# A change to a kernel

A Trainium2 kernel in Tile. Each change is traced through the code before it is run; then its result is given, and at the end why.

## The inputs

From the reference program:

~~~python
D_MODEL = 2048
BATCH = 1
SEQ = 256
DEPTH = 1
GRID_W = 64
MIX_W = D_MODEL
RWKV_W = MIX_W // 2
ATTN_W = MIX_W - RWKV_W
HEAD_DIM = 64
RWKV_HEADS = RWKV_W // HEAD_DIM
ATTN_Q_HEADS = ATTN_W // HEAD_DIM
ATTN_KV_HEADS = 4
KV_GROUPS = ATTN_Q_HEADS // ATTN_KV_HEADS
KV_W = ATTN_KV_HEADS * HEAD_DIM
DECAY_LORA = 96
AAA_LORA = 96
GATE_LORA = 256
GN_EPS = 64e-5
ROPE_THETA = 10000.0
ROPE_AXIS_DIM = HEAD_DIM // 2
Q_BLOCK = 128
NORM_EPS = 1e-6
PEER_HEADS = 8
PEER_KEY_DIM = 256
PEER_HALF = PEER_KEY_DIM // 2
N_KEYS = 128
N_EXPERTS = N_KEYS * N_KEYS
PEER_TOPK = 16
PEER_CHUNK = 128
RWKV_SPLITS = (RWKV_W, 2 * RWKV_W, 3 * RWKV_W,
               3 * RWKV_W + DECAY_LORA, 3 * RWKV_W + 2 * DECAY_LORA,
               3 * RWKV_W + 2 * DECAY_LORA + AAA_LORA, 3 * RWKV_W + 2 * DECAY_LORA + 2 * AAA_LORA)
RWKV_COLS = 3 * RWKV_W + 2 * DECAY_LORA + 2 * AAA_LORA + GATE_LORA
IN_SPLITS = (RWKV_COLS, RWKV_COLS + ATTN_W, RWKV_COLS + ATTN_W + KV_W)
def setup_inputs(seed: int = 0) -> dict:
    key = jax.random.key(seed)
    ks = jax.random.split(key, 32)
    L, D, C = DEPTH, D_MODEL, RWKV_W
    nrm = lambda k, shape, scale: jax.random.normal(k, shape, jnp.float32) * scale
    return {
        "x": nrm(ks[0], (BATCH, SEQ, D), 1.0),
        "w_in": nrm(ks[1], (L, D, IN_COLS), D ** -0.5),
        "mu_prev": jax.random.uniform(ks[2], (L, RWKV_COLS), jnp.float32, 0.0, 0.5),
        "mu_next": jax.random.uniform(ks[3], (L, RWKV_COLS), jnp.float32, 0.0, 0.5),
        "w0": jax.random.uniform(ks[4], (L, 2, C), jnp.float32, -6.0, -1.0),
        "w2": nrm(ks[5], (L, 2, DECAY_LORA, C), 0.5 * DECAY_LORA ** -0.5),
        "a0": nrm(ks[6], (L, 2, C), 0.1),
        "a2": nrm(ks[7], (L, 2, AAA_LORA, C), AAA_LORA ** -0.5),
        "g2": nrm(ks[8], (L, GATE_LORA, C), GATE_LORA ** -0.5),
        "k_k": 0.85 + nrm(ks[9], (L, C), 0.05),
        "k_a": 1.0 + nrm(ks[10], (L, C), 0.05),
        "r_k": nrm(ks[11], (L, RWKV_HEADS, HEAD_DIM), 0.1),
        "lnx_w": 1.0 + nrm(ks[12], (L, C), 0.02),
        "lnx_b": nrm(ks[13], (L, C), 0.01),
        "q_norm_w": 1.0 + nrm(ks[14], (L, HEAD_DIM), 0.02),
        "k_norm_w": 1.0 + nrm(ks[15], (L, HEAD_DIM), 0.02),
        "w_out": nrm(ks[16], (L, MIX_W, D), MIX_W ** -0.5),
        "norm1_w": 1.0 + nrm(ks[17], (L, D), 0.02),
        "norm2_w": 1.0 + nrm(ks[18], (L, D), 0.02),
        "w_pq": nrm(ks[19], (L, D, PEER_HEADS * PEER_KEY_DIM), D ** -0.5),
        "sub_keys": nrm(ks[20], (L, PEER_HEADS, 2, N_KEYS, PEER_HALF), PEER_HALF ** -0.5),
        "u_tab": nrm(ks[21], (L, N_EXPERTS, D), D ** -0.5),
        "v_tab": nrm(ks[22], (L, N_EXPERTS, D), 0.1),
        "normf_w": 1.0 + nrm(ks[23], (D,), 0.02),
    }
def setup_inputs(seed=0):
    import zlib
    import numpy as np
    out = dict(_drawn_inputs(seed))
    spreads = {}
    factors = {'w2': 5.91,
     'a0': 3.881,
     'k_k': 13.094,
     'k_a': 2.672,
     'lnx_w': 32.976,
     'lnx_b': 59.427,
     'q_norm_w': 8.0,
     'k_norm_w': 8.0,
     'norm1_w': 3.825,
     'norm2_w': 34.085,
     'normf_w': 8.29}
    for name, (base, spread) in spreads.items():
        noise = np.random.default_rng([zlib.crc32(name.encode()), seed]).standard_normal(out[name].shape)
        drawn = base * np.exp(spread * noise) if base else spread * noise
        out[name] = __import__('jax').numpy.asarray(drawn.astype(out[name].dtype))
    for name, factor in factors.items():
        out[name] = (out[name] * factor).astype(out[name].dtype)
    return out
~~~

## The kernel

This version passes the check below. Parts that the changes do not touch are left out, as marked.

~~~python
import numpy as np
import concourse.bass as bass
import concourse.tile as tile
from concourse import mybir
F = mybir.dt.float32
R = mybir.dt.float32r
BF = mybir.dt.bfloat16
U32 = mybir.dt.uint32
I32 = mybir.dt.int32
AF = mybir.ActivationFunctionType
OP = mybir.AluOpType
AX = mybir.AxisListType
PSUM = bass.MemoryType.PSUM
DRAM = bass.MemoryType.DRAM
PRM = {}
_o = 0
for _n, _w in (("mp", 30), ("mn", 30), ("w0", 16), ("a0", 16), ("kk", 8), ("ka", 8), ("rk", 8),
# ... lines 18 to 21 left out
CST = {}
_o = 0
for _n, _w in (("ident", 128), ("ones", 128), ("bones", 128), ("ml", 64), ("mr", 64),
               ("md", 32), ("h01", 2), ("carry", 256), ("iota", 128)):
    CST[_n] = (_o, _w)
    _o += _w
NCST = _o
RAWB = 4
# ... lines 30 to 35 stand in the diff
    def put(n, v):
        o, w = CST[n]
        c[:, o:o + w] = v.reshape(128, w)
    p = np.arange(128)
    h, l = p // 64, p % 64
    j = np.arange(64)
    put("ident", np.eye(128))
    put("ones", np.ones((128, 128)))
    put("bones", (h[:, None] == h[None]).astype(float))
    put("ml", (l[:, None] < j[None]).astype(float))
    put("mr", (l[:, None] <= j[None]).astype(float))
    put("md", -(l[:, None] % 32 < np.arange(32)[None]).astype(float))
    put("h01", np.stack([l < 32, l >= 32], 1).astype(float))
    put("carry", np.tile((np.arange(256) % 64 != 0).astype(float), (128, 1)))
    rot = np.zeros((128, 128))
    for q in range(128):
        b = q % 32
        if b < 16:
            rot[q + 16, q] = -1.0
        else:
            rot[q - 16, q] = 1.0
    swp = np.zeros((128, 128))
    swp[p, (p + 64) % 128] = 1.0
# ... lines 59 to 65 left out
    return c, np.concatenate([rot, swp, np.cos(ang), np.sin(ang)], 1).astype(np.float32)
def layout(i):
# ... lines 68 to 102 left out
    l2 = np.concatenate([f("w2")[0], f("a2")[0]], 0).reshape(4, 96, 4, 256)
# ... lines 104 to 112 left out
def body(tc, a, out, dbg={}):
    nc = tc.nc
    V, S, G, T = nc.vector, nc.scalar, nc.gpsimd, nc.tensor
    open_pools = []
    def pool(name, bufs=1, space=None, side=None):
        kw = {k: v for k, v in (("space", space), ("side", side)) if v is not None}
        if space is None or space == PSUM:
            kw["reuse_waits"] = "tile"
        c = tc.tile_pool(name=name, bufs=bufs, **kw)
        p = c.__enter__()
        open_pools.append((p, c))
        return p
# ... lines 125 to 131 left out
    def mm(o, l, r, start=True, stop=True):
        T.matmul(o, l, r, start=start, stop=stop, skip_group_check=True)
    def act(o, i, f=AF.Copy, **kw):
        S.activation(o, i, f, **kw)
    def tt(e, o, x, y, op):
        e.tensor_tensor(o, x, y, op=op)
# ... lines 138 to 141 left out
    C = lambda n: cst[:, CST[n][0]:CST[n][0] + CST[n][1]]
    Pm = lambda n, j=0, w=1: prm[:, PRM[n][0] + j:PRM[n][0] + j + w]
    ident, ones, bones = C("ident"), C("ones"), C("bones")
# ... lines 145 to 148 left out
    hw0 = der[:, 30:46]
    V.tensor_scalar(hw0, Pm("w0", 0, 16), 0.5, None, op0=OP.mult)
    ha0 = der[:, 46:62]
    V.tensor_scalar(ha0, Pm("a0", 0, 16), 0.5, None, op0=OP.mult)
    ka1 = der[:, 62:70]
    V.tensor_scalar(ka1, Pm("ka", 0, 8), -1.0, 1.0, op0=OP.mult, op1=OP.add)
# ... lines 155 to 157 left out
    rstdb = const.tile([128, 256], F)
# ... lines 159 to 167 left out
    def rsqrt(pool_, o, x, n, scale, add, guard=None):
        w = pool_.tile([128, 4, n], F, name=f"rs{n}")
        v, y, q, h = (w[:, j] for j in range(4))
        V.tensor_scalar(v, x, scale, add, op0=OP.mult, op1=OP.add)
        V.tensor_scalar(h.bitcast(I32), v.bitcast(I32), 1, None, op0=OP.logical_shift_right)
# ... lines 173 to 184 left out
    ps = pool("ps", 1, PSUM)
    NB = {"pr": 2, "pt": 1, "pc": 3}
    def bank(tag="pr"):
        return ps.tile([128, 512], F, name=tag, bufs=NB[tag])
    def pj(w=256):
        return pp.tile([128, w], F, name="pj")
    two = lambda p: p.rearrange("p (a b) -> p a b", a=2)
    stp = pool("st2")
    todo, raws, hl = [], {}, {}
    at_ = {"load": 0, "split": 0, "use": 0}
    def load_piece():
        i = at_["load"]
        raws[i] = stp.tile([128, 8, 128], F, name="raw", bufs=RAWB)
        todo[i][0](raws[i])
        at_["load"] += 1
    def split_piece():
        i = at_["split"]
        raw = raws.pop(i)
        H = stp.tile([128, 8, 128], R, name="wH", bufs=AHEAD + 1)
        L = stp.tile([128, 8, 128], R, name="wL", bufs=AHEAD + 1)
        act(H, raw)
        tt(todo[i][2], L, raw, H.bitcast(F), OP.subtract)
        hl[i] = (H, L)
        at_["split"] += 1
    def go():
        i = at_["use"]
        while at_["load"] < min(len(todo), i + AHEAD + RAWB):
            if at_["load"] >= at_["split"] + RAWB:
                split_piece()
            load_piece()
        while at_["split"] < min(len(todo), i + AHEAD + 1):
            split_piece()
        todo[i][1](*hl.pop(i))
        at_["use"] += 1
    def from_rows(src):
        return lambda raw: nc.sync.dma_start(raw, src)
    tasks = []
    def step():
        for t in list(tasks):
            if next(t, StopIteration) is StopIteration:
                tasks.remove(t)
    xp, done, zs, sgl_, tl_ = {}, set(), {}, [], []
# ... lines 227 to 240 stand in the diff
        V.scalar_tensor_tensor(zs[:, 1:], z[:, :-1], Pm("mp", n), zs[:, 1:], op0=OP.mult, op1=OP.add)
        V.scalar_tensor_tensor(zs[:, :-1], z[:, 1:], Pm("mn", n), zs[:, :-1], op0=OP.mult, op1=OP.add)
    def ev_lora(n, p):
        if n == 24:
            tl_.append(wk.tile([128, 4, 256], F, name="tl"))
        t = tl_[0][:, n - 24] if n < 28 else sgl[:, n - 28]
        yield from shift(n, p, t)
# ... lines 248 to 253 stand in the diff
    def ev_unit(n, p):
        nm, u, i = "rkv"[n // 8], n % 8 // 2, n % 2
        if i == 0:
            zs[nm, u] = wk.tile([128, 2, 256], F, name="z" + nm, bufs=2)
# ... lines 258 to 271 stand in the diff
                for b in range(2):
                    s = slice(b * 128, (b + 1) * 128)
# ... lines 274 to 280 stand in the diff
    def out_attn(n):
        def use(H, L):
            p = pj()
            for k in range(8):
                mm3(p, H[:, k], L[:, k], yS[0][:, 8 + k, 0], yS[0][:, 8 + k, 1], k == 0, k == 7)
            tasks.append(add_out([(n, p)]))
        return from_rows(a["wout"][n, :, 8:16, :]), use, V
# ... lines 288 to 296 left out
    def out_scan(m):
        def use(H, L):
            o = []
            for i in range(2):
                p = pj()
                for k in range(4):
                    mm3(p, H[:, 4 * i + k], L[:, 4 * i + k], yS[0][:, k, 0], yS[0][:, k, 1], k == 0, k == 3)
                o.append((2 * m + i, p))
            tasks.append(add_out(o))
        return two_rows(m, 0), use, V
    sqs = {}
    def square_sum(n):
        for b in range(2):
            mm(pss[:, b:b + 1], sqs[n][:, b * 128:(b + 1) * 128], ones[:, 0:1], n + b == 3, n == 15)
    def late(m):
        def use(H, L):
            for i in range(2):
                n = 2 * m + i
                p = bank()[:, :256] if n % 2 else pj()
# ... lines 316 to 337 left out
    def query(n, c):
        def use(H, L):
# ... lines 340 to 363 left out
        w = skp.tile([128, 128], F, name="mr", bufs=2)
# ... lines 365 to 367 left out
    def up(i, j, c, eng):
        def use(H, L):
            if c == 0:
                upp[i, j] = bank() if j else pj(512)
# ... lines 372 to 378 left out
        return from_rows(a["u"][2 * i + j, :, c:c + 8, :]), use, eng
    pd = {}
    def down(g, dc, e0, eng):
        last = g == 15 and dc == 3
        def part(b, e0, H, L):
            aH, aL = aHL[g]
            t = slice(b * 128, (b + 1) * 128)
            for e in range(2):
                mm3(pd[0][b], aH[:, e0 + e, t], aL[:, e0 + e, t], H[:, e], L[:, e], e0 + e == 0, e0 + e == 7)
        def use(H, L):
            H, L = (t.rearrange("p (e a) b -> p e (a b)", e=2) for t in (H, L))
            if e0 == 0:
                pd[0] = [bank("pc") for _ in range(2)]
            if last and e0 == 4:
                pd[1] = H, L
                return
            for b in range(2):
                if last and e0 == 6:
                    part(b, 4, *pd[1])
                part(b, e0, H, L)
                if e0 == 6:
                    o = acc[:, b, dc * 512:(dc + 1) * 512]
                    tt(V, o, pd[0][b], o, OP.add)
# ... lines 402 to 414 stand in the diff
    todo += [out_scan(m) for m in range(8)]
    NO = len(todo)
    todo += [late(m) for m in range(8)]
    todo += [query(n, c) for n in range(16) for c in (0, 8)]
    ups = [(i, j, c) for i in range(64) for j in range(2) for c in (0, 8)]
    eng_of = lambda: V if len(todo) % 3 == 0 else G
    for r, (i, j, c) in enumerate(ups[:4 * NSB]):
        todo.append(up(i, j, c, V if 9 <= r < ROUTE + 68 else G))
    for g in range(16):
        for dc in range(4):
            for e0 in range(0, 8, 2):
                todo.append(down(g, dc, e0, eng_of()))
        for x in ups[4 * NSB + 16 * g:4 * NSB + 16 * g + 16]:
            todo.append(up(*x, eng_of()))
# ... lines 429 to 434 left out
    pro = pool("pro", side="right")
    xrs = [pro.tile([128, 4, 256], F, name=f"xr{c}") for c in range(4)]
    def tokens(c):
        for k in range(4):
            n = 4 * c + k
            act(xS[:, n, 0], xrs[c][:, k], AF.Copy, scale=Pm("n1", n))
            V.scalar_tensor_tensor(xS[:, n, 1], xrs[c][:, k], Pm("n1", n), xS[:, n, 0].bitcast(F),
                                   op0=OP.mult, op1=OP.subtract)
    def squares(c):
        sq = pro.tile([128, 4, 256], F, name="xq", bufs=2)
        act(sq, xrs[c], AF.Square)
# ... lines 446 to 460 stand in the diff
    rstd = const.tile([128, 2, 1], F)
# ... lines 462 to 470 stand in the diff
            mm(pss[:, b:b + 1], sms[c][:, b * 128:(b + 1) * 128], ones[:, 0:1], c + b == 0, c == 3)
    rsqrt(const, rstd[:, :, 0], pss, 2, 1.0 / 2048, 1e-6)
    go()
    psb = bank("pt")[:, :256]
    for b in range(2):
        T.transpose(psb[:, b * 128:(b + 1) * 128], rstd.to_broadcast([128, 2, 128])[:, b], ident)
    act(rstdb, psb)
    step()
# ... lines 479 to 486 stand in the diff
        p = bank(bt)[:, :8].rearrange("p (b i h) -> p b i h", b=2, i=2)
        for b in range(2):
            for i in range(2):
                mm(p[:, b, i], sq[:, i, b * 128:(b + 1) * 128], bones[:, 0:128:64], b + i == 0, True)
        rsqrt(pl, s1, p.rearrange("p b i h -> p (b i h)"), 8, scale, add, guard)
    def headspread(s2, s1, bt="pr"):
        p = two(bank(bt))
        for i in range(2):
            for b in range(2):
                T.transpose(p[:, i, b * 128:(b + 1) * 128],
                            s2[:, 4 * b + 2 * i:4 * b + 2 * i + 2].rearrange("p h n -> p (h n)"), ident)
        return p
    def widen(pl, s1, name, bufs=1):
        s2 = pl.tile([128, 8, 64], F, name=name, bufs=bufs)
        act(s2, s1[:, :, None].to_broadcast([128, 8, 64]))
        return s2
    D2 = [dr.tile([4, 128, 4, 8, 64], F, name=f"D{u}") for u in range(4)]
    DV = [dr.tile([4, 128, 4, 64], F, name=f"V{u}") for u in range(4)]
    own = [slice(0, 64), slice(64, 128)]
    oth = own[::-1]
    Ptp = [wk.tile([128, 4, 65], F, name=f"Pt{i}") for i in range(2)]
    for i in range(2):
        V.memset(Ptp[i][:, :, 0:1], 1.0)
    def rev(t, d):
        return t[:, ::-1] if d else t
    c4 = lambda t: t.rearrange("p (c n) -> p c n", n=64)
    bc4 = lambda n, s: C(n)[s, None, :].to_broadcast([C(n)[s].shape[0], 4, C(n).shape[1]])
    ALL = slice(0, 128)
    tri, pcs, kks, ksums, los = {}, {}, {}, {}, {}
    def heads_of(u):
        if u % 2 == 0:
            k = u // 2
            tri[k] = (ldp.tile([128, 32, 32], F, name="L21", bufs=2), ldp.tile([128, 32, 32], F, name="Ld"))
# ... lines 520 to 526 stand in the diff
        yield
# ... lines 528 to 537 stand in the diff
            while not ((9 + 2 * u,) in done and (u < 2 or ("P", u - 2) in done)):
# ... lines 539 to 633 stand in the diff
                V.scalar_tensor_tensor(ksum[:, i], ksum[:, i], rkh[:, 2 * u + i:2 * u + i + 1], zr[:, i],
                                       op0=OP.mult, op1=OP.mult)
            yield
            p = bank()
            mm(p, bones, ksum)
            tt(V, yb[:, 2 * u:2 * u + 2], two(p), zv, OP.mult)
            done.add(("P", u))
    f32 = lambda t: t.rearrange("p a b -> p (a b)")
    inv = {}
    def inverse(k):
        Ld = tri[k][1]
        tt(V, Ld, Ld, C("md")[:, :, None].to_broadcast([128, 32, 32]), OP.mult)
        yield
        Ts = hole(0, [128, 32, 32])
        V.transpose(f32(Ts), f32(Ld))
        yield
        tm = hole(2, [128, 1024])
        for r in range(1, 31):
            o = tm[:, :(31 - r) * r].rearrange("p (t c) -> p t c", c=r)
            tt(V, o, Ts[:, r + 1:, r:r + 1].to_broadcast([128, 31 - r, r]),
               Ts[:, r:r + 1, :r].to_broadcast([128, 31 - r, r]), OP.mult)
# ... lines 655 to 663 left out
    def merge(k):
        L21 = tri[k][0]
        T1, T2 = inv[k]
        for j, u in enumerate((2 * k, 2 * k + 1)):
            TT = hole(2, [128, 16, 64])
            g = slice(16 * j, 16 * j + 16)
            for x in range(2):
                act(TT[:, :, 32 * x:32 * x + 32], T2[:, :, g].rearrange("p t g -> p g t"), AF.Copy,
                    scale=C("h01")[:, x:x + 1])
            p = bank().rearrange("p (g n) -> p g n", n=32)
            for i in range(16):
                for h in range(2):
                    mm(p[64 * h + 32:64 * h + 64, i], L21[64 * h:64 * h + 32, 16 * j + i],
                       T1[64 * h:64 * h + 32, :, 16 * j + i])
            G1 = hole(4, [128, 16, 32])
            for h in range(2):
                s = slice(64 * h + 32, 64 * h + 64)
                act(G1[s], p[s])
            yield
            p = bank().rearrange("p (g n) -> p g n", n=32)
            for i in range(16):
                for h in range(2):
                    s = slice(64 * h + 32, 64 * h + 64)
                    mm(p[64 * h:64 * h + 32, i], G1[s, i], T2[s, :, 16 * j + i])
            for h in range(2):
                s = slice(64 * h, 64 * h + 32)
                act(TT[s, :, 32:64], p[s])
            for ch in range(4):
                nc.sync.dma_start(D2[u][:, :, ch, 7].rearrange("c p n -> p c n"), TT[:, 4 * ch:4 * ch + 4])
            yield
# ... lines 694 to 745 stand in the diff
                yield
            yield from qk_block(g, Pm("qn"))
            done.add(("qk", g))
    pes, pts, sms_, pys = {}, {}, {}, {}
    def scores(e):
        at2 = pools["at2"]
# ... lines 752 to 763 stand in the diff
        pes[e] = at2.tile([128, 2, 256], F, name="pe", bufs=2)
        for b in range(2):
            act(pes[e][:, b], p[:, b], AF.Exp, scale=0.125, bias=mx[:, b:b + 1],
                accum_out=sms_[g][:, b, hq:hq + 1])
    def turned(e):
        p = two(bank())
        pe = pes.pop(e)
        for sb in range(2):
            for b in range(2):
                T.transpose(p[:, sb, b * 128:(b + 1) * 128], pe[:, b, sb * 128:(sb + 1) * 128], ident)
        pts[e] = pools["at2"].tile([128, 2, 256], F, name="pt", bufs=2)
        act(pts[e], p)
    def values(e):
        g, hq = divmod(e, 4)
        if hq == 0:
            pys[g] = bank("pt").rearrange("p (b a n) -> p b a n", a=4, n=64)
# ... lines 780 to 786 stand in the diff
            V.reciprocal(sms_[g], sms_[g])
# ... lines 788 to 794 stand in the diff
            if e > 1:
                values(e - 2)
            if 0 < e < 17:
                turned(e - 1)
            if e < 16:
                while ("qk", g) not in done:
                    yield
                scores(e)
            yield
    def attended():
        for g in range(4):
            while not (g in yA and yS):
                yield
            y = yA[g].rearrange("p b a n -> p b (a n)")
            p = two(bank())
            for j in range(2):
                for b in range(2):
                    T.transpose(p[:, j, b * 128:(b + 1) * 128], y[:, b, j * 128:(j + 1) * 128], ident)
            s = slice(8 + 2 * g, 10 + 2 * g)
            act(yS[0][:, s, 0], p)
            tt(V, yS[0][:, s, 1], p, yS[0][:, s, 0].bitcast(F), OP.subtract)
            yield
        done.add("A")
    QD = nc.scalar
    heads8 = [(j, ch, h) for j in range(2) for ch in range(4) for h in range(2)]
    p8 = lambda: bank("pc").rearrange("p (j c n) -> p j c n", j=2, c=4)
    def chunk_load(us, c):
        PK = [pools["ck"].tile([128, 4, 8, 64], F, name="PK", bufs=4) for _ in us]
        VV = pools["ck"].tile([128, 2, 4, 2, 64], F, name="VV", bufs=2)
        for j, u in enumerate(us):
            QD.dma_start(PK[j], D2[u][c])
            for h in range(2):
                QD.dma_start(VV[oth[h], j, :, h], DV[u][(c + h) % 4, oth[h]])
        return PK, VV
    def chain(k):
        us, Pc = (2 * k, 2 * k + 1), pcs[k]
        rwc = pools["rwc"]
        heads = heads8
        y = ldp.tile([128, 32, 32], F, name="L21", bufs=2)
        y = y.rearrange("p (j i a) b -> p j i (a b)", j=2, i=2).rearrange("p j i (c n) -> p j i c n", n=64)
        N = None
        nxt = chunk_load(us, 0)
        yield
        for c in range(4):
# ... lines 839 to 848 stand in the diff
                mm(pX[own[h], j, ch], PK[j][r, ch, h], VV[r, j, ch, h])
            X = rwc.tile([128, 2, 4, 64], F, name="X")
            act(X, pX)
            yield
            pY = p8()
            if c:
                for j, ch, h in heads:
                    mm(pY[own[h], j, ch], N[own[h], j, ch], PK[j][own[h], ch, 6], j + ch == 0, False)
            pU = p8()
            for j, ch, h in heads:
                mm(pU[own[h], j, ch], PK[j][own[h], ch, 7], X[own[h], j, ch])
            act(VV[own[0], :, :, 0], pU[own[0]], AF.Copy, scale=-1.0)
            V.tensor_scalar(VV[own[1], :, :, 1], pU[own[1]], -1.0, None, op0=OP.mult)
            yield
            if c < 3:
                pN = p8()
                for j, ch, h in heads:
                    mm(pN[own[h], j, ch], PK[j][:, ch, 4 + h], VV[:, j, ch, h])
                N2 = rwc.tile([128, 2, 4, 64], F, name="N", bufs=2)
                pcb = Pc[:, :, :, c:c + 1].to_broadcast([128, 2, 4, 64])
                if c:
# ... lines 870 to 875 stand in the diff
            if c < 2:
                act(yf, pY[:, :, 0:2])
                act(yw, pY[:, :, 2:4])
            else:
                tt(V, yf, pY[:, :, 0:2], yf, OP.add)
                tt(V, yw, pY[:, :, 2:4], yw, OP.add)
# ... lines 882 to 888 stand in the diff
        done.add(("C", k))
    def epilogue(u, y):
        rwc = pools["rwc"]
        j_ = u % 2
        g2 = rwc.tile([128, 2, 256], F, name=f"g2{j_}")
        nc.sync.dma_start(g2, a["g2"][u])
        p = bank("pc")
        mm(p, bones, y)
        V.scalar_tensor_tensor(y, two(p), -1.0 / 64, y, op0=OP.mult, op1=OP.add)
        q = rwc.tile([128, 2, 256], F, name="N", bufs=2)
        act(q, y, AF.Square)
        yield
        s1 = rwc.tile([128, 8], F, name=f"s1{j_}")
        headsum(rwc, q, s1, 1.0 / 64, 64e-5, bt="pc")
        s2 = widen(rwc, s1, "N", 2)
        yield
        tt(V, y, y, headspread(s2, s1, bt="pc"), OP.mult)
        for i in range(2):
            j = 2 * u + i
            act(y[:, i], y[:, i], AF.Identity, scale=Pm("lw", j), bias=Pm("lb", j))
        p = bank("pc")
        for i in range(2):
            for k in range(2):
                mm(p[:, i * 256:(i + 1) * 256], g2[:, k, i * 128:(i + 1) * 128], sgl[:, k], k == 0, k == 1)
# ... lines 913 to 918 stand in the diff
        act(yS[0][:, s, 0], y)
        tt(V, yS[0][:, s, 1], y, yS[0][:, s, 0].bitcast(F), OP.subtract)
    def chains():
        for k in range(2):
            while not (("M", k) in done and "ck" in pools):
                yield
            yield from chain(k)
    x2T = []
    x2 = lambda n: x2T[n // 4][:, n % 4]
    yS = []
    def reorder():
# ... lines 930 to 936 stand in the diff
            yield
# ... lines 938 to 944 stand in the diff
        if i == NX and not yS:
            yS.append(actp.tile([128, 16, 2, 256], R, name="xy"))
        if NX <= i < NA:
            ok = "A" in done and bool(x2T)
# ... lines 949 to 956 stand in the diff
    close(pools["ck"], pools["rwc"], pools["at2"], at, ldp, yB)
    close(yp)
    accp = pool("accp", side="right")
    hhp = pool("hhp", side="right")
    hh = hhp.tile([128, 16, 2, 256], R, name="hh")
    tk = pool("tk", side="right")
    skp = pool("skp", side="right")
    s2p = pool("s2p", side="right")
    pss = bank("pc")
# ... lines 966 to 968 left out
    for m in range(8):
        go()
# ... lines 971 to 974 left out
    rb2 = const.tile([128, 256], F, name="rstdb")
# ... lines 976 to 978 left out
    def sums(h, b):
        v, w = val[:, b, 2 * h], val[:, b, 2 * h + 1]
        cd = cds[h, b] = tk.tile([128, 80], F, name="cd", bufs=3)
        act(cd[:, 0:16], w, AF.Identity, bias=v[:, 0:1])
        for i in range(1, 8):
            act(cd[:, 8 + 8 * i:16 + 8 * i], w[:, 0:8], AF.Identity, bias=v[:, i:i + 1])
        act(cd[:, 72:80], v[:, 8:16], AF.Identity, bias=w[:, 0:1])
    def second():
        for h, b in list(cds):
            w = tk.tile([128, 80], F, name="mr2", bufs=2)
# ... lines 989 to 1018 left out
    SX.append(actp.tile([128, 16, 2, 256], F, name="xy"))
    def turn(b, c):
# ... lines 1021 to 1030 left out
        V.tensor_reduce(gs, gt, axis=AX.X, op=OP.add)
# ... lines 1032 to 1036 left out
        V.tensor_scalar(row, bx, 3, None, op0=OP.logical_shift_right)
        V.tensor_scalar(col, bx, 7, None, op0=OP.bitwise_and)
        mx, i0, g8 = (tk.tile([128, 128], F, name=n) for n in ("mx", "i0", "g8"))
        act(mx, bx, AF.Relu, bias=shift[:, 0:1])
        act(i0, row, AF.Relu, bias=shift[:, 1:2])
        act(g8, row, AF.Abs, bias=shift[:, 1:2])
        act(g8, g8, AF.Relu, bias=shift[:, 2:3], scale=-8.0)
# ... lines 1044 to 1104 left out
    for _ in parts:
# ... lines 1106 to 1160 left out
        act(fo, fo, AF.Copy, scale=rf)
# ... lines 1162 to 1217 left out
    for g in range(16):
        nxt = ready(g + 1) if g < 15 else iter(())
# ... lines 1220 to 1227 left out
        for _ in nxt:
# ... lines 1229 to 1231 left out
        if g == 10:
            for c in range(4):
                nfb.append(sp[0].tile([128, 512], F, name="S"))
# ... lines 1235 to 1250 left out
~~~

## The check

Each version is built for the chip and then run in the instruction-level simulator with its race detector on. The run must end, and the outputs must be finite and agree with the reference within bounds. A version can fail by a data race, a semaphore race, a deadlock, NaN or inf, wrong values, a read of memory that it has not written, or a refusal by the build. The simulator fills memory that was never written with NaN and refuses most reads of bytes that still belong to an earlier tile. Tile gives a tile its slot at its first write; tiles of one tag take their slots in the order in which the code first writes them, while other ready work may be reordered; a deadlock over slots is found when the kernel is built.

## Change 1, to the kernel above

~~~diff
--- before.py
+++ after.py
@@ -30,6 +30,7 @@
 NSB = 26
 AHEAD = 3
 ROUTE = 21
+IRATE = (3, 4)
 EXPC = float(np.exp(-0.5))
 def constants():
     c = np.zeros((128, NCST), np.float32)
@@ -227,14 +228,14 @@
     def x_block(n, c, evict):
         def use(H, L):
             if c == 0:
-                xp[n] = pj()
+                xp[n] = bank()[:, :256] if n == 24 else pj()
             for k in range(8):
                 mm3(xp[n], H[:, k], L[:, k], xS[:, c + k, 0], xS[:, c + k, 1], c + k == 0, c + k == 15)
             if c:
                 tasks.append(evict(n, xp.pop(n)))
         return from_rows(a["win"][n, :, c:c + 8, :]), use, V
     def shift(n, p, zs):
-        z = wk.tile([128, 256], F, name="z", bufs=2)
+        z = pools.get("at2", wk).tile([128, 256], F, name="z", bufs=2)
         tt(V, z, p, rstdb, OP.mult)
         act(zs, z, AF.Identity, scale=c0[:, n:n + 1])
         yield
@@ -248,6 +249,8 @@
         yield
         if n < 26:
             act(t, t, AF.Tanh)
+        if n == 27:
+            done.add("tl")
         elif n > 27:
             act(t, t, AF.Tanh, scale=0.5)
             G.tensor_scalar(t, t, 0.5, 0.5, op0=OP.mult, op1=OP.add)
@@ -258,14 +261,18 @@
         yield from shift(n, p, zs[nm, u][:, i])
         done.add((n,))
     def ev_attn(n, p):
-        tt(V, zA[:, (n - 30) // 2, n % 2], p, rstdb, OP.mult)
+        g = (n - 30) // 2
+        if g not in zA:
+            zA[g] = (at if g in (0, 4) else pools["at2"]).tile([128, 2, 256], F, name=f"zA{g}")
+        tt(V, zA[g][:, n % 2], p, rstdb, OP.mult)
         done.add((n,))
         yield
-    pv2 = []
+    pv2, vA, zA, pools = [], [], {}, {}
     def v_piece(c):
         def use(H, L):
             if c == 0:
                 pv2.extend(pj() for _ in range(2))
+                vA.append(at.tile([128, 2, 256], F, name="vA"))
             H, L = (t.rearrange("p (a b) n -> p a (b n)", b=2) for t in (H, L))
             for k in range(4):
                 kk_ = 4 * c + k
@@ -274,7 +281,7 @@
                     mm3(pv2[b], xS[:, kk_, 0, s], xS[:, kk_, 1, s], H[:, k], L[:, k], kk_ == 0, kk_ == 15)
             if c == 3:
                 for b in range(2):
-                    act(vA[:, b], pv2[b], AF.Identity, scale=rstd[:, b])
+                    act(vA[0][:, b], pv2[b], AF.Identity, scale=rstd[:, b])
                 done.add("V")
         return (lambda raw: nc.sync.dma_start(raw.rearrange("p (a b) n -> p a (b n)", b=2),
                                               a["wv"][:, 4 * c:4 * c + 4, :])), use, V
@@ -402,13 +409,15 @@
                     if g == 15:
                         finish(b, dc, o)
         return from_rows(a["v"][g, dc, :, e0:e0 + 2].rearrange("p e (a b) -> p (e a) b", a=4)), use, eng
-    blocks = [(n, ev_lora) for n in range(24, 30)]
+    blocks = [(8, ev_unit), (9, ev_unit)] + [(n, ev_lora) for n in range(24, 28)]
     for u in range(4):
-        blocks += [(b + 2 * u + i, ev_unit) for b in (8, 0, 16) for i in range(2)]
+        blocks += [(b + 2 * u + i, ev_unit) for b in (8, 0, 16)[u == 0:] for i in range(2)]
     blocks += [(n, ev_attn) for n in (38, 39, 30, 31)]
     todo += [x_block(n, c, ev) for n, ev in blocks for c in (0, 8)]
     todo += [v_piece(c) for c in range(4)]
+    NQ = len(todo)
     todo += [x_block(n, c, ev_attn) for n in range(32, 38) for c in (0, 8)]
+    todo += [x_block(n, c, ev_lora) for n in (28, 29) for c in (0, 8)]
     NX = len(todo)
     todo += [out_attn(n) for n in range(16)]
     NA = len(todo)
@@ -446,15 +455,16 @@
         sm = pro.tile([128, 256], F, name="xs", bufs=4)
         V.tensor_reduce(sm, sq.rearrange("p k t -> p t k"), axis=AX.X, op=OP.add)
         return sm
-    for c in range(4):
+    nc.sync.dma_start(xrs[0], a["xT"][:, 0:4, :])
+    load_piece()
+    for c in range(1, 4):
         nc.sync.dma_start(xrs[c], a["xT"][:, 4 * c:4 * c + 4, :])
-        if c == 1:
+        if c > 1:
             load_piece()
-    load_piece()
     nc.sync.dma_start(cst, a["cst"])
     tokens(0)
+    split_piece()
     tokens(1)
-    split_piece()
     tokens(2)
     split_piece()
     tokens(3)
@@ -462,9 +472,11 @@
     dr = pool("dr", 1, DRAM)
     wk = pool("wk", 1)
     go()
+    go()
     sms = [squares(0), squares(1)]
     go()
     sms += [squares(2), squares(3)]
+    go()
     pss = bank("pt")[:, 0:2]
     for c in range(4):
         for b in range(2):
@@ -479,8 +491,6 @@
     close(pro)
     ldp = pool("ldp", 1, side="right")
     at = pool("at", side="right")
-    zA = at.tile([128, 5, 2, 256], F, name="zA")
-    vA = at.tile([128, 2, 256], F, name="vA")
     go()
     step()
     def headsum(pl, sq, s1, scale, add, guard=None, bt="pr"):
@@ -520,7 +530,7 @@
             pcs[k] = ldp.tile([128, 2, 4, 4], F, name="Pc", bufs=2)
         zk = zs["k", u]
         kk = kks[u] = wk.tile([128, 2, 256], F, name="kk", bufs=2)
-        kq = wk.tile([128, 2, 256], F, name="kq")
+        kq = ksums[u] = wk.tile([128, 2, 256], F, name="ks", bufs=2)
         for i in range(2):
             act(kk[:, i], zk[:, i], AF.Copy, scale=Pm("kk", 2 * u + i))
         act(kq, kk, AF.Square)
@@ -528,10 +538,10 @@
         s1 = wk.tile([128, 8], F, name="s1")
         headsum(wk, kq, s1, 1.0, 0.0, 1e12)
         yield
-        s2 = widen(wk, s1, "kq")
+        s2 = kq.rearrange("p i t -> p (i t)").rearrange("p (g n) -> p g n", n=64)
+        act(s2, s1[:, :, None].to_broadcast([128, 8, 64]))
         yield
         tt(V, kk, kk, headspread(s2, s1), OP.mult)
-        ksums[u] = wk.tile([128, 2, 256], F, name="ks", bufs=2)
         done.add(("head", u))
     def all_heads():
         for u in range(4):
@@ -539,95 +549,115 @@
                 yield
             yield from heads_of(u)
             yield
-    def operands(u, i):
-        zk, zr, zv = (zs[n, u] for n in "krv")
-        kk, ksum, Pc = kks[u], ksums[u], pcs[u // 2][:, u % 2]
+    def operands(u, i, d):
+        zk, kk, ksum, Pc = zs["k", u], kks[u], ksums[u], pcs[u // 2][:, u % 2]
         L21, Ld = tri[u // 2]
         tl = tl_[0]
         tile_ = lambda shape, n: wk.tile(shape, F, name=f"{n}{i}")
-        for d in range(2):
-            ch = 2 * d + i
-            j = 2 * u + i
-            lo = los[u, d]
-            p = bank()
-            mm(p[:, :256], lo[:, 0, i * 128:(i + 1) * 128], tl[:96, d])
-            mm(p[:, 256:], lo[:, 1, i * 128:(i + 1) * 128], tl[:96, 2 + d])
-            sg, av, a2 = (tile_([128, 256], n) for n in ("sg", "av", "a2"))
-            act(sg, p[:, :256], AF.Tanh, scale=0.5, bias=hw0[:, d * 8 + j:d * 8 + j + 1])
-            act(av, p[:, 256:], AF.Tanh, scale=0.5, bias=ha0[:, d * 8 + j:d * 8 + j + 1])
-            G.tensor_scalar(sg, sg, 0.5, 0.5, op0=OP.mult, op1=OP.add)
-            G.tensor_scalar(av, av, 0.5, 0.5, op0=OP.mult, op1=OP.add)
-            G.tensor_scalar(a2, av, Pm("ka", j), ka1[:, j:j + 1], op0=OP.mult, op1=OP.add)
-            vp = tile_([128, 5, 64], "vp")
-            G.tensor_copy(vp[:, 1:5], c4(rev(zv[:, i], d)))
-            G.tensor_copy(vp[:, 0], c4(rev(zv[:, i], d))[:, 3])
-            yield
-            cs = tile_([128, 256], "cs")
-            V.tensor_tensor_scan(cs, C("carry"), rev(sg, d), 0.0, op0=OP.mult, op1=OP.add)
-            Pt = Ptp[i]
-            iP = tile_([128, 256], "iP")
-            act(Pt[:, :, 1:], c4(cs), AF.Exp, scale=-EXPC)
-            act(iP, cs, AF.Exp, scale=EXPC)
-            act(Pc[:, ch], Pt[:, :, 64])
-            tt(V, av, kk[:, i], av, OP.mult)
-            kd = ksum[:, i] if d == 0 else a2
-            tt(V, kd, zk[:, i], a2, OP.mult)
-            yield
-            AK = tile_([128, 4, 2, 64], "AK")
-            pk = tile_([128, 4, 7, 64], "pk")
+        ch = 2 * d + i
+        j = 2 * u + i
+        lo = los[u, d]
+        p = bank()
+        mm(p[:, :256], lo[:, 0, i * 128:(i + 1) * 128], tl[:96, d])
+        mm(p[:, 256:], lo[:, 1, i * 128:(i + 1) * 128], tl[:96, 2 + d])
+        sg, av, a2 = (tile_([128, 256], n) for n in ("sg", "av", "a2"))
+        act(sg, p[:, :256], AF.Tanh, scale=0.5, bias=hw0[:, d * 8 + j:d * 8 + j + 1])
+        act(av, p[:, 256:], AF.Tanh, scale=0.5, bias=ha0[:, d * 8 + j:d * 8 + j + 1])
+        G.tensor_scalar(sg, sg, 0.5, 0.5, op0=OP.mult, op1=OP.add)
+        G.tensor_scalar(av, av, 0.5, 0.5, op0=OP.mult, op1=OP.add)
+        G.tensor_scalar(a2, av, Pm("ka", j), ka1[:, j:j + 1], op0=OP.mult, op1=OP.add)
+        yield
+        yield
+        cs = tile_([128, 256], "cs")
+        V.tensor_tensor_scan(cs, C("carry"), rev(sg, d), 0.0, op0=OP.mult, op1=OP.add)
+        Pt = Ptp[i]
+        iP = tile_([128, 256], "iP")
+        act(Pt[:, :, 1:], c4(cs), AF.Exp, scale=-EXPC)
+        act(iP, cs, AF.Exp, scale=EXPC)
+        act(Pc[:, ch], Pt[:, :, 64])
+        tt(V, av, kk[:, i], av, OP.mult)
+        kd = ksum[:, i] if d == 0 else a2
+        tt(V, kd, zk[:, i], a2, OP.mult)
+        yield
+        yield
+        while not {(1 + 2 * u,), (17 + 2 * u,)} <= done:
+            yield
+        zr, zv = zs["r", u], zs["v", u]
+        AK = tile_([128, 4, 3, 64], "AK")
+        pk = tile_([128, 4, 7, 64], "pk")
+        tt(V, AK[:, :, 0], c4(rev(av, d)), c4(iP), OP.mult)
+        tt(V, AK[:, :, 1], c4(rev(kd, d)), c4(iP), OP.mult)
+        act(AK[own[1], :, 2], AK[own[1], :, 0])
+        tt(V, pk[:, :, 0], c4(rev(kk[:, i], d)), Pt[:, :, 0:64], OP.mult)
+        tt(V, pk[:, :, 6], c4(rev(zr[:, i], d)), Pt[:, :, 1:], OP.mult)
+        if d:
+            tt(V, ksum[:, i], ksum[:, i], kd, OP.add)
+        vp = tile_([128, 5, 64], "vp")
+        G.tensor_copy(vp[:, 1:5], c4(rev(zv[:, i], d)))
+        G.tensor_copy(vp[:, 0], c4(rev(zv[:, i], d))[:, 3])
+        half.add((u, i, d))
+        yield
+        yield
+        while turn:
+            yield
+        turn.add(1)
+        vf = vp.rearrange("p c n -> p (c n)")
+        p = bank()
+        for w in range(4):
+            T.transpose(p[:, w * 128:(w + 1) * 128], vf[:, w * 64:w * 64 + 128], ident)
+        Ah = [[AK[s, c, h:h + 2].rearrange("p a n -> p (a n)") for h, s in enumerate(own)] for c in range(4)]
+        ph = [bank("pc").rearrange("p (c n) -> p c n", c=4) for _ in own]
+        for c in range(4):
             for h, s in enumerate(own):
-                tt(V, AK[s, :, h], c4(rev(av, d))[s], c4(iP)[s], OP.mult)
-                tt(V, AK[s, :, 1 - h], c4(rev(kd, d))[s], c4(iP)[s], OP.mult)
-                tt(V, pk[s, :, h], c4(rev(kk[:, i], d))[s], Pt[s, :, 0:64], OP.mult)
-            tt(V, pk[:, :, 6], c4(rev(zr[:, i], d)), Pt[:, :, 1:], OP.mult)
-            if d:
-                tt(V, ksum[:, i], ksum[:, i], kd, OP.add)
-            yield
-            vf = vp.rearrange("p c n -> p (c n)")
-            p = bank()
-            for w in range(4):
-                T.transpose(p[:, w * 128:(w + 1) * 128], vf[:, w * 64:w * 64 + 128], ident)
-            ph = [bank("pc").rearrange("p (c n) -> p c n", c=4) for _ in own]
-            for c in range(4):
-                for h, s in enumerate(own):
-                    mm(ph[h][:, c], AK[s, c].rearrange("p a n -> p (a n)"), pk[s, c, h:7:6 - h])
-            pa = bank("pt")
-            for c in range(4):
-                T.transpose(pa[:, c * 128:(c + 1) * 128], AK[:, c].rearrange("p a n -> p (a n)"), ident)
-            p = p.rearrange("p (w h n) -> p w h n", w=4, h=2)
-            Vm = tile_([128, 4, 64], "Vm")
-            for h in range(2):
-                act(Vm[oth[h]], p[oth[h], :, h])
-            nc.sync.dma_start(DV[u][:, :, ch].rearrange("w p n -> p w n"), Vm)
-            yield
-            g = 16 * (u % 2) + 4 * ch
+                mm(ph[h][:, c], Ah[c][h], pk[s, c, 0:7:6])
+        pa = bank("pt").rearrange("p (c h n) -> p c h n", c=4, h=2)
+        for c in range(4):
             for h, s in enumerate(own):
-                p = ph[h]
-                tt(V, pk[oth[h], :, h], p[oth[h], :, 0:64], bc4("ml", oth[h]), OP.mult)
-                tt(V, pk[:, :, 2 + h], p[:, :, 64:128], bc4("mr", ALL), OP.mult)
-                act(L21[64 * h:64 * h + 32, g:g + 4], p[64 * h:64 * h + 32, :, 32:64], AF.Copy, scale=-1.0)
-                for b in range(2):
-                    q = slice(64 * h + 32 * b, 64 * h + 32 * b + 32)
-                    act(Ld[q, :, g:g + 4], p[q, :, 32 * b:32 * b + 32].rearrange("p g t -> p t g"))
-            act(pk[:, :, 4:6], pa.rearrange("p (c h n) -> p c h n", c=4, h=2))
-            nc.sync.dma_start(D2[u][:, :, ch, 0:7].rearrange("c p x n -> p c x n"), pk)
-            yield
+                T.transpose(pa[:, c, h], Ah[c][h], ident[s, s])
+        p = p.rearrange("p (w h n) -> p w h n", w=4, h=2)
+        Vm = tile_([128, 4, 64], "Vm")
+        for h in range(2):
+            act(Vm[oth[h]], p[oth[h], :, h])
+        nc.sync.dma_start(DV[u][:, :, ch].rearrange("w p n -> p w n"), Vm)
+        yield
+        yield
+        g = 16 * (u % 2) + 4 * ch
+        for h, s in enumerate(own):
+            p = ph[h]
+            tt(V, pk[oth[h], :, 1], p[oth[h], :, 0:64], bc4("ml", oth[h]), OP.mult)
+            tt(V, pk[:, :, 2 + h], p[:, :, 64:128], bc4("mr", ALL), OP.mult)
+            act(L21[64 * h:64 * h + 32, g:g + 4], p[64 * h:64 * h + 32, :, 32:64], AF.Copy, scale=-1.0)
+            for b in range(2):
+                q = slice(64 * h + 32 * b, 64 * h + 32 * b + 32)
+                act(Ld[q, :, g:g + 4], p[q, :, 32 * b:32 * b + 32].rearrange("p g t -> p t g"))
+        act(pk[:, :, 4:6], pa)
+        turn.clear()
+        D = D2[u][:, :, ch].rearrange("c p x n -> p c x n")
+        nc.sync.dma_start(D[own[0], :, 0:7], pk[own[0]])
+        for x, y in ((slice(0, 1), slice(1, 2)), (slice(1, 2), slice(0, 1)), (slice(2, 7), slice(2, 7))):
+            nc.sync.dma_start(D[own[1], :, x], pk[own[1], :, y])
+        fin[u] = fin.get(u, 0) + 1
+    half, turn = set(), set()
     fin = {}
-    def lane(i):
+    def operand_tasks():
+        last = {}
         for u in range(4):
-            while not (("head", u) in done and (17 + 2 * u,) in done and (1 + 2 * u,) in done):
+            while not (("head", u) in done and "tl" in done):
                 yield
-            if i == 0:
-                for d in range(2):
-                    los[u, d] = wk.tile([96, 2, 256], F, name=f"lo{d}")
-                    nc.sync.dma_start(los[u, d], a["l2"][u][:, d::2])
-            for _ in range(1 + 2 * i):
-                yield
-            yield from operands(u, i)
-            fin[u] = fin.get(u, 0) + 1
+            for d in range(2):
+                los[u, d] = wk.tile([96, 2, 256], F, name=f"lo{d}")
+                nc.sync.dma_start(los[u, d], a["l2"][u][:, d::2])
+            for d in range(2):
+                for i in range(2):
+                    while i in last and last[i] not in half:
+                        yield
+                    last[i] = (u, i, d)
+                    tasks.append(operands(u, i, d))
+                    for _ in range(3):
+                        yield
     def bonuses():
         for u in range(4):
-            while fin.get(u, 0) < 2:
+            while fin.get(u, 0) < 4:
                 yield
             ksum, zr, zv = ksums[u], zs["r", u], zs["v", u]
             for i in range(2):
@@ -694,52 +724,47 @@
         done.add(("M", k))
     def inverses():
         for k in range(2):
-            while ("P", 2 * k + 1) not in done:
+            while fin.get(2 * k + 1, 0) < 4:
                 yield
-            rate = (3, 4)[k]
+            rate = IRATE[k]
             for n, _ in enumerate(inverse(k)):
                 if n % rate == rate - 1:
                     yield
             yield
             yield from merge(k)
-    def late_pools():
-        pools["at2"] = pool("at2", side="right")
-        rope = pools["at2"].tile([128, 768], F, name="rope")
-        nc.sync.dma_start(rope, a["rope"])
-        for n, (s, e) in {"rot": (0, 128), "swp": (128, 256), "cos": (256, 512), "sin": (512, 768)}.items():
-            RP[n] = rope[:, s:e]
-        kW.append(pools["at2"].tile([128, 2, 256], F, name="kW"))
-    pools, RP, kW = {}, {}, []
+    rope = at.tile([128, 768], F, name="rope")
+    nc.sync.dma_start(rope, a["rope"])
+    RP = {"rot": rope[:, 0:128], "swp": rope[:, 128:256], "cos": rope[:, 256:512], "sin": rope[:, 512:768]}
+    kW = at.tile([128, 2, 256], F, name="kW")
     c2 = lambda n: RP[n][:, None, :].to_broadcast([128, 2, 256])
     def qk_block(n, w):
-        at2 = pools["at2"]
-        z = zA[:, n]
-        q = at2.tile([128, 2, 256], F, name="aq")
+        z = zA[n]
+        q = at.tile([128, 2, 256], F, name="aq")
         act(q, z, AF.Square)
         act(z, z, AF.Copy, scale=w)
         yield
-        s1 = at2.tile([128, 8], F, name="s1")
-        headsum(at2, q, s1, 1.0 / 64, 1e-6)
-        yield
-        s2 = widen(at2, s1, "aq")
+        s1 = at.tile([128, 8], F, name="s1")
+        headsum(at, q, s1, 1.0 / 64, 1e-6)
+        yield
+        s2 = widen(at, s1, "aq")
         yield
         tt(V, z, z, headspread(s2, s1), OP.mult)
         yield
         p = bank()
         mm(p, RP["rot"], z)
-        q = at2.tile([128, 2, 256], F, name="aq")
+        q = at.tile([128, 2, 256], F, name="aq")
         tt(V, q, two(p), c2("sin"), OP.mult)
         tt(V, z, z, c2("cos"), OP.mult)
         yield
         tt(V, z, z, q, OP.add)
         yield
     def all_qk():
-        while not ({(38,), (39,)} <= done and "at2" in pools):
+        while not {(38,), (39,)} <= done:
             yield
         yield from qk_block(4, Pm("kn"))
         p = bank()
-        mm(p, RP["swp"], zA[:, 4])
-        act(kW[0], two(p))
+        mm(p, RP["swp"], zA[4])
+        act(kW, two(p))
         yield
         for g in range(4):
             while not {(30 + 2 * g,), (31 + 2 * g,)} <= done:
@@ -752,12 +777,12 @@
         g, hq = divmod(e, 4)
         i, h = divmod(hq, 2)
         s = slice(64 * h, 64 * h + 64)
-        kt = zA[s, 4, g // 2] if g % 2 == h else kW[0][s, g // 2]
+        kt = (zA[4] if g % 2 == h else kW)[s, g // 2]
         if hq == 0:
             sms_[g] = at2.tile([128, 2, 4], F, name="sm", bufs=2)
         p = two(bank())
         for b in range(2):
-            mm(p[:, b], zA[s, g, i, b * 128:(b + 1) * 128], kt)
+            mm(p[:, b], zA[g][s, i, b * 128:(b + 1) * 128], kt)
         mx = at2.tile([128, 2], F, name="mx", bufs=2)
         V.tensor_reduce(mx, p, axis=AX.X, op=OP.max)
         V.tensor_scalar(mx, mx, -0.125, None, op0=OP.mult)
@@ -780,7 +805,7 @@
         py, pt = pys[g], pts.pop(e)
         for b in range(2):
             for sb in range(2):
-                mm(py[:, b, hq], pt[:, sb, b * 128:(b + 1) * 128], vA[:, sb, g * 64:(g + 1) * 64],
+                mm(py[:, b, hq], pt[:, sb, b * 128:(b + 1) * 128], vA[0][:, sb, g * 64:(g + 1) * 64],
                    sb == 0, sb == 1)
         if hq == 3:
             yA[g] = pools["at2"].tile([128, 2, 4, 64], F, name="yA")
@@ -788,7 +813,7 @@
             tt(V, yA[g], py, sms_[g][:, :, :, None].to_broadcast([128, 2, 4, 64]), OP.mult)
     yA = {}
     def attend():
-        while not (NX <= at_["use"] + 2 and ("P", 3) in done and "V" in done and ("qk", 0) in done):
+        while not ("at2" in pools and "V" in done and ("qk", 0) in done):
             yield
         for e in range(18):
             g, hq = divmod(e, 4)
@@ -839,10 +864,6 @@
             PK, VV = nxt
             if c < 3:
                 nxt = chunk_load(us, c + 1)
-            if c:
-                act(VV[own[0], :, :, 0], N[own[0]])
-                V.tensor_copy(VV[own[1], :, :, 1], N[own[1]])
-                yield
             pX = p8()
             for j, ch, h in heads:
                 r = ALL if c else oth[h]
@@ -870,6 +891,8 @@
                     tt(V, N2, pN, N, OP.add)
                 tt(V, N2, N2 if c else pN, pcb, OP.mult)
                 N = N2
+                for h in range(2):
+                    V.tensor_copy(nxt[1][own[h], :, :, h], N[own[h]])
             for j, ch, h in heads:
                 mm(pY[own[h], j, ch], VV[:, j, ch, h], PK[j][:, ch, 2 + h], not c, True)
             yf, yw = y[:, :, :, c], y[:, :, :, 3 - c, ::-1]
@@ -882,7 +905,7 @@
             yield
         es = [epilogue(u, y[:, j].rearrange("p a c n -> p a (c n)")) for j, u in enumerate(us)]
         for _ in es[0]:
-            next(es[1])
+            next(es[1], None)
             yield
         for _ in es[1]:
             pass
@@ -913,6 +936,8 @@
         gt = rwc.tile([128, 2, 256], F, name=f"g2{j_}")
         act(gt, two(p))
         yield
+        while not yS:
+            yield
         tt(V, y, y, yb[:, 2 * u:2 * u + 2], OP.add)
         tt(V, y, y, gt, OP.mult)
         s = slice(2 * u, 2 * u + 2)
@@ -930,7 +955,7 @@
         while ("P", 3) not in done:
             yield
         close(wk)
-        late_pools()
+        pools["at2"] = pool("at2", side="right")
         pools["rwc"] = pool("rwc", 1)
         pools["ck"] = pool("ck")
         while ("M", 1) not in done:
@@ -938,7 +963,8 @@
         for k in range(4):
             x2T.append(hole(k, [128, 4, 256]))
             nc.sync.dma_start(x2T[k], a["xT"][:, 4 * k:4 * k + 4])
-    tasks += [all_heads(), lane(0), lane(1), bonuses(), inverses(), reorder(), all_qk(), attend(), attended(), chains()]
+    tasks += [all_heads(), operand_tasks(), bonuses(), inverses(), reorder(), all_qk(), attend(), attended(), chains()]
+    slots = 0
     while at_["use"] < NO or ("C", 1) not in done:
         i = at_["use"]
         ok = i < NO
@@ -949,8 +975,13 @@
         elif NA <= i < NO:
             ok = ("C", 0) in done
         for u in range(2, 4):
-            if 12 + 12 * u < i < NX and ("P", u - 2) not in done:
+            if 8 + 12 * u < i < NX and ("P", u - 2) not in done:
                 ok = False
+        if NQ < i < NX and "at2" not in pools:
+            ok = False
+        slots += 1
+        if "at2" in pools and i < NX and slots % 2:
+            ok = False
         if ok:
             go()
         step()
~~~

### Trace

1. Hunks in order.
- `IRATE` names the old rates.
- `x_block` puts block 24's PSUM in tag `pr`.
- `shift` takes `z` from `at2` when that pool is open.
- `ev_lora` adds `done.add("tl")` at n == 27.
- `ev_attn` and `v_piece` allocate `zA[g]` and `vA` lazily.
- `blocks` starts with 8 and 9 and keeps 24..27. Loras 28 and 29 move behind the new `NQ`, after blocks 32..37.
- The prologue reorders loads and runs two more `go()`.
- `heads_of` merges tags `kq` and `ks`.
- `operands` becomes one task per (u, i, d): `AK` grows to three parts, `pa` takes 64-row transposes, and the `D2` store is split.
- `operand_tasks` replaces `lane`; `inverses` and `bonuses` wait on `fin`.
- Rope tiles move to `at`.
- `attend` waits on `at2`.
- `chain` moves the N copy to its producer; `epilogue` waits on `yS`.
- `reorder` opens `at2` directly. The main loop gains a gate at `NQ` and a half rate after `at2`.

2. Does the `ev_lora` branch still cover each n? For 24 and 25, Tanh runs and both later tests are false. For 26 nothing runs, for 27 only the flag is set, and 28 and 29 take `elif n > 27`. Tasks 24..26 were appended earlier with the same yields, so "tl" follows all four `tl` writes.

3. Could an early eviction read `rstdb` before it is written? Four `go()` finish blocks 8 and 9, which only appends generators; the fifth opens block 24 in `bank()[:, :256]`. The first `step()` follows `act(rstdb, psb)`, which closes this. In the prologue, three `load_piece()` precede two `split_piece()`, within `RAWB = 4`.

4. Is the new `AK`/`pk` layout equivalent? For h = 0, `Ah` is parts 0:2 = (av, kd). For h = 1 it is parts 1:3 = (kd, av), with part 2 copied on `own[1]`. The old code had the same pair orders. `pk` now holds kk in slot 0 on all rows and the masked product in slot 1. The old `own[1]` rows had them exchanged, and the store pairs `(slice(0, 1), slice(1, 2))` and `(slice(1, 2), slice(0, 1))` exchange them in DRAM. `pk` slots 0..6 are all written before the stores. The layout holds.

5. `T.transpose(pa[:, c, h], Ah[c][h], ident[s, s])` alternates K = 64 at rows 0 and rows 64, both into the one `pt` bank and all four quadrants. The Trainium skill's page on PSUM says that TensorE writes from different row tiles into one bank × quadrant collide if they overlap, and software must keep them apart. `ph` keeps a bank per h; `pa` does not. Nothing but queue order separates the eight transposes. This is a possible bank conflict; whether the simulator models overlap of two instructions on one TensorE queue is not settled by the printed lines.

6. Do `half` and `turn` block forever? `turn` is added before the transposes and cleared two yields later by the same task, with no wait between. `half` is added before the `turn` wait. Inputs `(1+2u,)` and `(17+2u,)` come from blocks whose gate `8 + 12 * u < i` needs only P(u−2). For u = 2, i may reach 33 before P0. Blocks 0..9 (todos 0..19) include all of u = 0, so P0 is reachable; u = 1 ends at todo 31, so P1 is too. No cycle appears.

7. Is the moved N copy in `chain` sound? `nxt[1][own[h], :, :, h]` is the next chunk's VV, while `chunk_load` writes only `oth[h]`. For c ≥ 1, `pX` reads ALL after both. Later U overwrites `own[h]` with −pU, after `pX`, and `pN` and `pY` follow. That order matches the old one.

8. Who writes `sgl` before `epilogue` reads it? The reader is `mm(p[...], g2[:, k, ...], sgl[:, k], k == 0, k == 1)`; the writers are only `ev_lora(28)` and `ev_lora(29)`, through `t = ... sgl[:, n - 28]`. Count todos: blocks are 2 + 4 + 4 + 18 + 4 = 32, so 64 pieces, plus 4 v pieces, giving NQ = 68. Then 12 pieces for 32..37 and 4 for 28, 29, so NX = 84. Block 28 ends at piece 81 and block 29 at piece 83.

9. The gate `if NQ < i < NX and "at2" not in pools: ok = False` holds i at 69 or less until `at2` opens. Afterwards `slots % 2` lets one `go()` through per two slots. Pieces 69..83 are 15 pieces, so piece 83 falls about 28 slots after `at2`, piece 81 about 24, and the task's yields in `shift` and `ev_lora` come on top.

10. When does chain 0 reach the read? `chains` needs ("M", 0) and "ck". `reorder` opens `at2`, `rwc` and `ck` together after P3, and it precedes `chains` in the task list. `chain` yields once after the first load, then three times per c (after X, after the VV writes, at the end of the trip): 13 yields. The epilogue yields after `act(q, ...)` and after `widen`, and the third piece issues the `sgl` matmul: about 15 slots after the chain starts. No wait on 28, 29 or `yS` stands before it.

11. Could M0 be late enough to save it? `inverses` starts at fin[1] = 4. Operand tasks are spaced by three yields, so the eight tasks of u = 2, 3 need at least 24 slots more. Inverse 0 yields every third item at rate 3; r runs over 30 trips, so about 11 to 20 slots depending on the left-out lines 655 to 663. Merge adds four yields plus one. So M0 stands near 16 to 25 slots after fin[1] = 4, while P3 comes near 30 or more. M0 is then ready when `ck` opens, and the read comes about 15 slots later against writes at 26 to 31.

12. Does `while not yS: yield` cover it? It stands after `act(gt, two(p))`, so the `sgl` matmul has already been emitted. `yS` is made only at i == NX, the slot after piece 83, and whenever that loop spins the read has preceded the finished write of `sgl[:, 1]`. Tile orders by the code's order, so a read emitted first gets no dependence on the later write. In the old order 24..29 were the first blocks, so `sgl` was complete long before.

13. Remaining places, briefly. `zA[4]` and `zA[0]` live in `at` and others in `at2`, and pieces of 32..37 evict only after the gate, so `pools["at2"]` exists. Piece 68 only opens block 32. `z` for 28 and 29 uses `at2` after `wk` closes. The `rope` load precedes its readers.

14. Weighing. The `pa` transposes come earlier in time but collide only if overlap on one queue counts. The `sgl` read precedes every write on the program order counted, though part of M0's count lies in left-out lines. Forecast: the version should fail by reading `sgl` before loras 28 and 29 write it, seen as a read of unwritten memory; a bank conflict at `pa` is the second candidate.

Verdict before the run: it reads memory that it has not written, or goes out of bounds (chance of passing: 17 in 100).

### Result

The version deadlocked.

~~~text
DeadlockException: Deadlock detected!
Tile yA_5442 (needed by I-5444, InstTensorTensor from kernel.py::138) is waiting for a slot of tag 'yA' (without tag= or offset=, a tile's tag is its name) of pool 'at2' (bufs=1); all of that tag's slots are held by yA_5107.
Tile pt_5465 (needed by I-5466, InstMatmult from kernel.py::134) is waiting for a slot of tag 'pt' (without tag= or offset=, a tile's tag is its name) of pool 'ps' (bufs=1); all of that tag's slots are held by pt_5144.
Tile raw_5570 (needed by I-5571, InstDMACopy from kernel.py::221) is waiting for a slot of tag 'raw' (without tag= or offset=, a tile's tag is its name) of pool 'st2' (bufs=4); all of that tag's slots are held by raw_5323, raw_5366, raw_5408, raw_5486.
If the tiles on a line above must be live at the same time, raise bufs= for their tag or give some of them another tag.
  line 1278, in kernel: with tile.TileContext(nc, schedule_with_timeline_sim=True) as tc:
~~~

## Trying a fix

The one 'yA' slot is held by yA_5107, and yA_5442, the next group's tile, waits. `attended` releases a group by its transposes, but they wait for `yS`, made at i == NX. The change starts `attend` once "at2" opens, some 28 slots before NX. values(3) comes at e = 5 and values(7) at e = 9, so the second tile's first write precedes the first tile's readers in the code. pt_5465 waits behind pt_5144, whose reader writes yA_5442; raw_5570 is likely stuck behind them. With one 'yA' slot, the `yA` write of a later group must follow the transposes of the one before; a flag supplies that order without space. The same slip stands in `epilogue`: `sgl` is read before loras 28 and 29 write it, and `yS` appears too early to prove those writes.

~~~diff
--- before.py
+++ after.py
@@ -253,4 +253,5 @@
             done.add("tl")
         elif n > 27:
+            done.add((n,))
             act(t, t, AF.Tanh, scale=0.5)
             G.tensor_scalar(t, t, 0.5, 0.5, op0=OP.mult, op1=OP.add)
@@ -818,4 +819,6 @@
         for e in range(18):
             g, hq = divmod(e, 4)
+            while hq == 1 and g > 1 and ("y", g - 2) not in done:
+                yield
             if e > 1:
                 values(e - 2)
@@ -839,4 +842,5 @@
             act(yS[0][:, s, 0], p)
             tt(V, yS[0][:, s, 1], p, yS[0][:, s, 0].bitcast(F), OP.subtract)
+            done.add(("y", g))
             yield
         done.add("A")
@@ -930,4 +934,6 @@
             j = 2 * u + i
             act(y[:, i], y[:, i], AF.Identity, scale=Pm("lw", j), bias=Pm("lb", j))
+        while not {(28,), (29,)} <= done:
+            yield
         p = bank("pc")
         for i in range(2):
~~~

Values 7, 11 and 15 now wait at e = 9, 13 and 17 until group g - 2 is transposed, so each yA tile's readers precede its successor. Pieces up to 83 depend on neither wait, so `yS` and both lora flags still arrive; each flag is set in the same step as its writes. No tile is added. The remaining risks are the `pa` transposes from two row tiles into one bank and a slot fault hidden behind this deadlock. Chance of passing: 66 in 100.

The patched version failed with a data race.

~~~text
PsumBankConflict: PSUM bank conflict (core 0): PE WRITE(pt_1141) and the earlier PE WRITE(pt_1141) both use PSUM bank 2, partitions 0-31, and nothing orders them: the earlier instruction is PE instruction #611 and engine PE is only synchronized with PE instructions through #526. PSUM collision: two Tensor Engine matmuls from different row tiles (stationary operands at SBUF partitions 0 and 64, tiling mode 64x128) write the same PSUM bank quadrant (partitions 0-127 and 0-127) without ordering. The PE array runs different row tiles of one tiling mode concurrently; on trn2 this is NRT error 1004 (PSUM_COLLISION) at 4 or more fp32 columns per matmul and silently wrong sums at 1-2 columns. Order the two with a semaphore wait, or put them on different banks. (neuron-cc's scheduler fences such pairs, in a pass concourse does not run; Tile serializes the accesses to each PSUM bank.)
[cut]
~~~

### A second try, on top of the first

The first fault is gone: the build's deadlock no longer appears, and a second fault that it hid now shows. The message, cut after its first conflict, gives two PE writes to pt_1141 in bank 2, with stationary operands at partitions 0 and 64 in mode 64x128 and nothing ordering PE instruction #611. Step 5 of the trace found this place. `pa` is one 'pt' bank, and `T.transpose(pa[:, c, h], Ah[c][h], ident[s, s])` alternates rows 0:64 and 64:128, each writing all 128 partitions. The change replaced one 128-row transpose per c. A repair must give each row half its own bank, as `ph` has. Two of the three 'pc' banks serve `ph` and `turn` admits one task, so the third can serve h = 1, which keeps 'pt' for h = 0.

~~~diff
--- before.py
+++ after.py
@@ -612,8 +612,8 @@
             for h, s in enumerate(own):
                 mm(ph[h][:, c], Ah[c][h], pk[s, c, 0:7:6])
-        pa = bank("pt").rearrange("p (c h n) -> p c h n", c=4, h=2)
+        pa = [bank(t)[:, :256].rearrange("p (c n) -> p c n", c=4) for t in ("pt", "pc")]
         for c in range(4):
             for h, s in enumerate(own):
-                T.transpose(pa[:, c, h], Ah[c][h], ident[s, s])
+                T.transpose(pa[h][:, c], Ah[c][h], ident[s, s])
         p = p.rearrange("p (w h n) -> p w h n", w=4, h=2)
         Vm = tile_([128, 4, 64], "Vm")
@@ -632,5 +632,6 @@
                 q = slice(64 * h + 32 * b, 64 * h + 32 * b + 32)
                 act(Ld[q, :, g:g + 4], p[q, :, 32 * b:32 * b + 32].rearrange("p g t -> p t g"))
-        act(pk[:, :, 4:6], pa)
+        for h in range(2):
+            act(pk[:, :, 4 + h], pa[h])
         turn.clear()
         D = D2[u][:, :, ch].rearrange("c p x n -> p c x n")
~~~

Each bank now receives transposes from one row half only, and its four columns blocks hold what the old view held, so slots 4 and 5 of `pk` keep their values. The count of 'pc' is exactly three, all read before `turn.clear()`, and the printed users in `chain` start after P3. The other printed 64-row products either use a bank per h or write disjoint quadrants. A fault later in the kernel may still be hidden. Chance of passing: 72 in 100.

The patched version passed the check.

The run confirms that both reported faults are gone and that PSUM suffices; it was not a run on a chip. The patch cures both and keeps the early start of `attend`, but `attend` now stops at e = 9 until `yS` exists. No run tested the `sgl` wait alone, and no run confirmed that `sgl` was read too early: the first try states it as a fact, but it rests on a count that passes through the left-out lines 655 to 663. The second try says that a repair must give each row half its own bank; that is one repair, and the message names another, a semaphore wait between the two. The second forecast's two kinds of 64-row product leave out `mm(p[:, b], zA[g][s, i, b * 128:(b + 1) * 128], kt)`: it fills all quadrants, safely, from one row half.

## Why change 1 failed

Tiles of one tag are first written in code order, and one buffer admits the next tile only after all uses of the last. `NX <= at_["use"] + 2` protected `yA` before the change: `yS` followed soon after the start of `attend`.

The second fault has its own rule: two row tiles of one tiling mode must not write one bank × quadrant without a wait or an explicit drain between them. The old transposes of `AK` used all 128 rows, so they formed one row tile.

On a chip. The build stops while the instructions are being ordered, so no program exists and nothing reaches a chip.

The trace in hindsight. No step visited the early start of `attend`. Step 1 noted "`attend` waits on `at2`", and nothing followed it to `yA`. Step 6 looked for endless waits in `half`, `turn` and the block gate, and closed with "No cycle appears"; slots of single-buffer tags were not checked. Steps 9 and 12 already held the delay and the late making of `yS`; beside `while not (g in yA and yS)` in `attended` and `name="yA"` with one buffer they show two live tiles. The forecast of step 14, a read of unwritten memory, was therefore not the first failure.

Step 5 was right about the rule and the place of the second fault, and left open whether the simulator models it; the first try's run shows that it does. The `sgl` order of steps 8 to 12 was never reported by a run, since the first two faults stopped the check earlier and the patched version waits for loras 28 and 29.

To carry over. When a producer task is allowed to start earlier, compare the number of tiles it makes with its tag's `bufs` until the reader's own wait, here `yS`, can be met. A reader emitted after the next tile's first write cannot be counted on to free that slot. When a product over all rows is split into row halves, keep the halves from writing one bank × quadrant unordered: give each half its own PSUM bank or its own quadrants, or put a wait between them.
